# A change to a kernel

A Trainium2 kernel in Tile. Each change is traced through the code before it is run; then its result is given, and at the end why.

## The inputs

From the reference program:

~~~python
D_MODEL = 1024
BATCH = 1
SEQ = 1024
DEPTH = 2
N_MIXERS = 2
N_A_LAYERS = (DEPTH + N_MIXERS - 1) // N_MIXERS
N_B_LAYERS = DEPTH // N_MIXERS
D_FF = 4 * D_MODEL
RMS_EPS = 1e-6
ROPE_THETA = 10000.0
N_MOD = 6
D_RNN = 1280
LRU_BLOCKS = 5
LRU_BLOCK = D_RNN // LRU_BLOCKS
CONV_WIDTH = 4
LRU_C = 8.0
N_HEADS = 16
HEAD_DIM = D_MODEL // N_HEADS
KV_DIM = HEAD_DIM
IDX_HEADS = 8
IDX_DIM = 64
TOPK_MAX = 256
Q_BLOCK = 128
B_WIDTHS = (N_HEADS * HEAD_DIM, KV_DIM, KV_DIM, IDX_HEADS * IDX_DIM, IDX_DIM, IDX_HEADS)
B_IN = sum(B_WIDTHS)
B_SPLITS = tuple(int(v) for v in np.cumsum(B_WIDTHS)[:-1])
kernel_name = "hybrid_rglru_dsa_adaln_trunk"
_drawn_inputs = setup_inputs
def setup_inputs(seed: int = 0) -> dict:
    key = jax.random.key(seed)
    ks = iter(jax.random.split(key, 32))
    f32 = jnp.float32
    def nrm(shape, scale):
        return jax.random.normal(next(ks), shape, f32) * scale
    x = nrm((BATCH, SEQ, D_MODEL), 1.0)
    c = nrm((BATCH, D_MODEL), 1.0)
    norm_mix_g = 1.0 + nrm((DEPTH, D_MODEL), 0.02)
    norm_ffn_g = 1.0 + nrm((DEPTH, D_MODEL), 0.02)
    ada_w = nrm((DEPTH, D_MODEL, N_MOD * D_MODEL), D_MODEL ** -0.5)
    ada_b = nrm((DEPTH, N_MOD * D_MODEL), 0.01)
    a_w_in = nrm((N_A_LAYERS, D_MODEL, 2 * D_RNN), D_MODEL ** -0.5)
    a_conv_w = nrm((N_A_LAYERS, CONV_WIDTH, D_RNN), CONV_WIDTH ** -0.5)
    a_conv_b = nrm((N_A_LAYERS, D_RNN), 0.01)
    a_gate_r_w = nrm((N_A_LAYERS, LRU_BLOCKS, LRU_BLOCK, LRU_BLOCK), LRU_BLOCK ** -0.5)
    a_gate_r_b = nrm((N_A_LAYERS, D_RNN), 0.01)
    a_gate_i_w = nrm((N_A_LAYERS, LRU_BLOCKS, LRU_BLOCK, LRU_BLOCK), LRU_BLOCK ** -0.5)
    a_gate_i_b = nrm((N_A_LAYERS, D_RNN), 0.01)
    a_pow = jax.random.uniform(next(ks), (N_A_LAYERS, D_RNN), f32, 0.9, 0.999)
    s = a_pow ** (1.0 / LRU_C)
    a_lambda = jnp.log(s) - jnp.log1p(-s)
    a_w_out = nrm((N_A_LAYERS, D_RNN, D_MODEL), D_RNN ** -0.5)
    b_w_in = nrm((N_B_LAYERS, D_MODEL, B_IN), D_MODEL ** -0.5)
    b_q_norm_g = 1.0 + nrm((N_B_LAYERS, HEAD_DIM), 0.02)
    b_k_norm_g = 1.0 + nrm((N_B_LAYERS, KV_DIM), 0.02)
    b_w_out = nrm((N_B_LAYERS, N_HEADS * HEAD_DIM, D_MODEL), (N_HEADS * HEAD_DIM) ** -0.5)
    ffn_w1 = nrm((DEPTH, D_MODEL, D_FF), D_MODEL ** -0.5)
    ffn_w2 = nrm((DEPTH, D_FF, D_MODEL), D_FF ** -0.5)
    return {"x": x, "c": c, "norm_mix_g": norm_mix_g, "norm_ffn_g": norm_ffn_g,
            "ada_w": ada_w, "ada_b": ada_b, "a_w_in": a_w_in, "a_conv_w": a_conv_w,
            "a_conv_b": a_conv_b, "a_gate_r_w": a_gate_r_w, "a_gate_r_b": a_gate_r_b,
            "a_gate_i_w": a_gate_i_w, "a_gate_i_b": a_gate_i_b, "a_lambda": a_lambda,
            "a_w_out": a_w_out, "b_w_in": b_w_in, "b_q_norm_g": b_q_norm_g,
            "b_k_norm_g": b_k_norm_g, "b_w_out": b_w_out, "ffn_w1": ffn_w1, "ffn_w2": ffn_w2}
def setup_inputs(seed=0):
    import zlib
    import numpy as np
    out = dict(_drawn_inputs(seed))
    spreads = {}
    factors = {'norm_mix_g': 3.127,
     'norm_ffn_g': 3.694,
     'a_conv_b': 3.728,
     'a_gate_r_b': 8.0,
     'a_gate_i_b': 8.0,
     'b_q_norm_g': 24.32,
     'b_k_norm_g': 29.172}
    for name, (base, spread) in spreads.items():
        noise = np.random.default_rng([zlib.crc32(name.encode()), seed]).standard_normal(out[name].shape)
        drawn = base * np.exp(spread * noise) if base else spread * noise
        out[name] = __import__('jax').numpy.asarray(drawn.astype(out[name].dtype))
    for name, factor in factors.items():
        out[name] = (out[name] * factor).astype(out[name].dtype)
    return out
~~~

## The kernel

This version passes the check below. Parts that the changes do not touch are left out, as marked.

~~~python
from contextlib import ExitStack
import numpy as np
import concourse.bass as bass
import concourse.tile as tile
from concourse import mybir
from concourse.masks import make_identity
FT = mybir.dt.float32
FR = mybir.dt.float32r
BF = mybir.dt.bfloat16
I32 = mybir.dt.int32
AF = mybir.ActivationFunctionType
OP = mybir.AluOpType
AX = mybir.AxisListType
S = 1024
D = 1024
KT = 8
HT = 512
P = 128
FF = 4096
DR = 1280
NBLK = 5
EPS = 1e-6
NEG = -1e30
FLAG = -3e38
DEAD = -1e38
TOPK = 256
GELU_C = 0.7978845608028654
ROPE_INV = [
# ... lines 29 to 36 left out
INS = ["x", "c", "norm_mix_g", "norm_ffn_g", "ada_w", "ada_b", "a_w_in", "a_conv_w", "a_conv_b",
       "a_gate_r_w", "a_gate_r_b", "a_gate_i_w", "a_gate_i_b", "a_lambda", "a_w_out", "b_w_in",
       "b_q_norm_g", "b_k_norm_g", "b_w_out", "ffn_w1", "ffn_w2"]
class Norm:
    def __init__(self, T, h):
        self.T, self.h = T, h
    def sq(self, kt):
        T, nc = self.T, self.T.nc
        x = T.x[self.h, kt]
        if kt == 0:
            self.acc = T.nlong()
            nc.scalar.activation(self.acc, x, AF.Square)
        else:
            sq = T.nshort()
            nc.scalar.activation(sq, x, AF.Square)
            nc.vector.tensor_tensor(self.acc, self.acc, sq, op=OP.add)
    def sq_all(self):
        for kt in range(KT):
            self.sq(kt)
    def stat(self, sums=None):
        T, nc = self.T, self.T.nc
        if sums is None:
            sums = T.ps()[:, 0:4]
            for c in range(4):
                nc.tensor.matmul(sums[:, c:c + 1], self.acc[:, c * P:(c + 1) * P], T.ones[:, 0:1],
                                 start=True, stop=True)
        r = T.small([P, 4], "rs")
        nc.vector.tensor_scalar(r, sums, 1.0 / D, EPS, op0=OP.mult, op1=OP.add)
        r2 = T.small([P, 4], "rs")
        nc.gpsimd.tensor_tensor(r2, r, T.mhalf[:, 0:4], op=OP.pow)
        self.dg = T.nlong()
        for c in range(4):
            nc.vector.tensor_scalar(self.dg[:, c * P:(c + 1) * P], T.ident, r2[:, c:c + 1], None, op0=OP.mult)
    def bc(self, keep=None):
        T, nc = self.T, self.T.nc
        ps = T.ps() if keep is None else T.pd()[:, 0]
        nc.tensor.matmul(ps, T.ones, self.dg, start=True, stop=True)
        if keep is not None:
            self.rstd = keep
            nc.scalar.copy(self.rstd, ps)
        else:
            self.rstd = ps
    def apply1(self, kt, A, sh, first=False):
        T, nc = self.T, self.T.nc
        t = T.nshort()
# ... lines 82 to 86 left out
            nc.scalar.activation(t, t, AF.Identity, bias=b, scale=a)
            nc.vector.tensor_tensor(hl, t, hh.bitcast(FT), op=OP.subtract)
        else:
            nc.vector.tensor_tensor(t, T.x[self.h, kt], self.rstd, op=OP.mult)
            nc.vector.tensor_scalar(t, t, a, b, op0=OP.mult, op1=OP.add)
            nc.scalar.copy(hh, t)
            nc.gpsimd.tensor_tensor(hl, t, hh.bitcast(FT), op=OP.subtract)
        return hh, hl
    def apply(self, A, sh):
        return [self.apply1(kt, A, sh) for kt in range(KT)]
class FFN:
    NP = FF // 256
    def __init__(self, T, l, g2, hx, tail):
        self.T, self.l, self.g2, self.hx, self.tail = T, l, g2, hx, tail
        self.W1, self.W2, self.H = {}, {}, {}
    def load1(self, p):
        T, w1 = self.T, self.T.i["ffn_w1"]
        self.W1[p] = [T.weights(w1[self.l, q * 512:(q + 1) * 512, p * 256:(p + 1) * 256]
                                .rearrange("(k p) c -> p k c", p=P), [4, 256]) for q in range(2)]
    def load2(self, p, c):
        T, w2 = self.T, self.T.i["ffn_w2"]
        self.W2[p, c] = T.weights(w2[self.l, 2 * p * P:(2 * p + 2) * P, c * 512:(c + 1) * 512]
                                  .rearrange("(j p) c -> p j c", p=P), [2, 512])
    def f1(self, p, h, square="dve", mid={}):
        T, nc = self.T, self.T.nc
        pd = T.pd()
        for kt in range(KT):
            if kt in mid:
                mid[kt]()
            wh, wl = self.W1[p][kt // 4]
            for j in range(2):
                s = slice(j * P, (j + 1) * P)
                T.mm3(pd[:, j], (wh[:, kt % 4, s], wl[:, kt % 4, s]), self.hx[h][kt], kt == 0, kt == KT - 1)
        for j in range(2):
            r = T.tmp("r")
            nc.scalar.activation(r, pd[:, j], AF.Relu)
            if square == "dve":
                nc.vector.tensor_tensor(r, r, r, op=OP.mult)
            else:
                nc.scalar.activation(r, r, AF.Square)
            qh, ql = T.hidR(), T.hidR()
            nc.scalar.copy(qh, r)
            nc.any.tensor_tensor(ql, r, qh.bitcast(FT), op=OP.subtract)
            self.H[p, h, j] = (qh, ql)
            T.pump()
    def f2(self, ps_, h, m0=0, m1=KT, load=False):
        T, nc = self.T, self.T.nc
        kk = [(p, j) for p in ps_ for j in range(2)]
        for m in range(m0, m1):
            if load and m % 4 == 0:
                for p in ps_:
                    self.load2(p, m // 4)
            ps = T.ps()
            s = slice(m % 4 * P, (m % 4 + 1) * P)
            for k, (p, j) in enumerate(kk):
                wh, wl = self.W2[p, m // 4]
                T.mm3(ps, (wh[:, j, s], wl[:, j, s]), self.H[p, h, j], k == 0, k == len(kk) - 1)
            xt = T.x[h, m]
            nc.vector.scalar_tensor_tensor(xt, ps, self.g2[:, m:m + 1], xt, op0=OP.mult, op1=OP.add)
            if ps_[-1] == self.NP - 1:
                self.tail(h, m)
            T.pump()
    def single(self, h, p0=0, mid={}, done=0):
        NP = self.NP
        for p in range(p0, min(p0 + 4, NP)):
            if p >= p0 + done:
                self.load1(p)
                self.f1(p, h, "act", mid)
        for p in range(p0, NP, 2):
            self.f2([p, p + 1], h, load=True)
            for q in (p + 4, p + 5):
                if q < NP:
                    self.load1(q)
                    self.f1(q, h, "act", mid)
class Trunk:
    def __init__(self, ctx, tc, ins, out):
        self.ctx, self.tc, self.nc = ctx, tc, tc.nc
        self.i, self.out = ins, out
        nc = self.nc
        self.const = ctx.enter_context(tc.tile_pool(name="const", bufs=1))
        self.wp = ctx.enter_context(tc.tile_pool(name="wp", bufs=5))
        self.smp = ctx.enter_context(tc.tile_pool(name="smp", bufs=6))
        self.np = ctx.enter_context(tc.tile_pool(name="np", bufs=3))
        self.act = ctx.enter_context(tc.tile_pool(name="act", bufs=54))
        self.psum = ctx.enter_context(tc.tile_pool(name="psum", bufs=8, space=bass.MemoryType.PSUM))
        self.dram = ctx.enter_context(tc.tile_pool(name="dram", bufs=1, space=bass.MemoryType.DRAM))
        self.tp = None
        self.n = 0
        self.x, self.xd = {}, {}
        self.fill = []
        self.fillpe = []
        self.bg, self.rate, self.due = None, 1, 0
        self.lo = [1]
        self.ada_late = []
        self.ident = self.const.tile([P, P], FT, name="ident")
        make_identity(nc, self.ident)
        self.identR = self.const.tile([P, P], FR, name="identR")
        nc.vector.tensor_copy(self.identR, self.ident)
        self.ones = self.const.tile([P, P], FT, name="ones")
        nc.vector.memset(self.ones, 1.0)
        self.mhalf = self.const.tile([P, 32], FT, name="mhalf")
        nc.vector.memset(self.mhalf, -0.5)
    def nm(self, s):
        self.n += 1
        return f"{s}{self.n}"
    def ps(self):
        return self.psum.tile([P, 512], FT, name=self.nm("ps"), tag="ps", bufs=4)
    def pd(self):
        return self.psum.tile([P, 2, 512], FT, name=self.nm("pd"), tag="pd", bufs=2)
    def tile(self):
        return self.act.tile([P, HT], FT, name=self.nm("a"), tag="a")
    def tileR(self):
        return self.act.tile([P, HT], FR, name=self.nm("a"), tag="a")
    def tmp(self, s="t"):
        return self.tp.tile([P, HT], FT, name=self.nm(s), tag="t")
    def tmpR(self, s="t"):
        return self.tp.tile([P, HT], FR, name=self.nm(s), tag="t")
    def nlong(self):
        return self.np.tile([P, HT], FT, name=self.nm("nl"), tag="nl", bufs=4)
    def nshort(self):
        return self.np.tile([P, HT], FT, name=self.nm("ns"), tag="ns")
    def hidR(self):
        return self.tmpR("hid") if self.layer == 0 or self.hidpool else self.tileR()
    def small(self, shape, tag):
        return self.smp.tile(shape, FT, name=self.nm(tag), tag=tag)
    def pepump(self, n=1):
        for _ in range(n):
            if self.fillpe:
                self.fillpe.pop(0)()
    def mix(self, w=1):
        self.due += w * self.rate
        while self.due >= 1 and self.bg is not None:
            self.due -= 1
            if next(self.bg, self) is self:
                self.bg = None
    def finish(self):
        for _ in self.bg or ():
            pass
        self.bg = None
    def pump(self, n=1):
        for _ in range(n):
            if self.fill:
                self.fill.pop(0)()
    def drain(self):
        while self.fill:
            self.fill.pop(0)()
    def weights(self, srcs, shape):
        nc = self.nc
        raw = self.wp.tile([P] + shape, FT, name=self.nm("raw"), tag="raw", bufs=3)
        if not isinstance(srcs, list):
            srcs = [(Ellipsis, srcs)]
        for idx, src in srcs:
            nc.sync.dma_start(raw if idx is Ellipsis else raw[idx], src)
        wh = self.wp.tile([P] + shape, FR, name=self.nm("wh"), tag="wh")
        wl = self.wp.tile([P] + shape, FR, name=self.nm("wl"), tag="wl")
        nc.scalar.copy(wh, raw)
        self.lo.append(self.lo.pop(0))
        eng = nc.gpsimd if self.lo[-1] else nc.vector
        eng.tensor_tensor(wl, raw, wh.bitcast(FT), op=OP.subtract)
        return wh, wl
    def mm3(self, out, w, x, start, stop):
        pe = self.nc.tensor
        (wh, wl), (xh, xl) = w, x
        pe.matmul(out, wh, xh, start=start, stop=False)
        pe.matmul(out, wh, xl, start=False, stop=False)
        pe.matmul(out, wl, xh, start=False, stop=stop)
    def params(self):
        nc, i = self.nc, self.i
        self.col = self.const.tile([P, 224], FT, name="col")
# ... lines 256 to 262 left out
        q.dma_start(t2[32:72, 0:P], i["a_conv_w"].rearrange("l w (k p) -> (l w k) p", p=P))
        for a, n in enumerate(["a_conv_b", "a_gate_r_b", "a_gate_i_b", "a_lambda"]):
            q.dma_start(t2[72 + 10 * a:82 + 10 * a, 0:P], i[n].rearrange("l (k p) -> (l k) p", p=P))
        ps = self.ps()
# ... lines 267 to 269 left out
        nc.vector.tensor_copy(col[:, 0:216], ps[:, 0:216])
        self.ada_b = lambda l, j: col[:, 8 + l * 48 + j * 8:8 + l * 48 + j * 8 + 8]
        self.gmix = lambda l: col[:, 104 + l * 8:112 + l * 8]
        self.gffn = lambda l: col[:, 120 + l * 8:128 + l * 8]
        self.convw = lambda w, k: col[:, 136 + w * 10 + k:137 + w * 10 + k]
        self.convb = lambda k: col[:, 176 + k:177 + k]
        th = self.small([P, 8], "th")
        nc.scalar.activation(th, col[:, 0:8], AF.Tanh, scale=0.5)
        self.cond = self.const.tile([P, 8], FT, name="cond")
        nc.vector.scalar_tensor_tensor(self.cond, th, 1.0, col[:, 0:8], op0=OP.add, op1=OP.mult)
        nc.vector.tensor_scalar(self.cond, self.cond, 0.5, None, op0=OP.mult)
    def lru_params(self):
        nc, col = self.nc, self.col
        hb = self.const.tile([P, 20], FT, name="hb")
        nc.vector.tensor_scalar(hb, col[:, 186:206], 0.5, None, op0=OP.mult)
        self.hbr = lambda k: hb[:, k:k + 1]
        self.hbi = lambda k: hb[:, 10 + k:11 + k]
        lam = col[:, 206:216]
        v = nc.vector
# ... lines 289 to 303 left out
        sp = self.const.tile([P, 20], FT, name="sp")
# ... lines 305 to 307 left out
        v.tensor_scalar(sp[:, 10:20], acc, -4.0, None, op0=OP.mult)
        self.sp = lambda k: sp[:, k:k + 1]
        self.nsp = lambda k: sp[:, 10 + k:11 + k]
    def ada_fill(self, chunks):
        todo = []
        for c in chunks:
            macs, fin = self.ada(*c)
            todo += macs[:3] + self.ada_late + macs[3:]
            self.ada_late = [fin]
        self.fill += todo + [lambda: None] * 3 + self.ada_late
        self.ada_late = []
    def ada(self, l, j, gain=None):
        nc = self.nc
        m = self.const.tile([P, KT], FT, name=f"mod{l}{j}")
        self.mod[l, j] = m
        st = {}
        def mac(k):
            if k == 0:
                st["acc"] = [self.tile(), self.tile()]
            s = self.cond[:, k:k + 1]
            for c in range(2):
                r = self.tile()
# ... lines 330 to 336 left out
        def fin():
            t = self.small([P, KT], "adat")
            for c in range(2):
                ps = self.ps()
# ... lines 341 to 346 left out
            else:
                t2 = self.small([P, KT], "adat")
                nc.vector.tensor_tensor(t2, t, self.ada_b(l, j), op=OP.add)
                nc.vector.scalar_tensor_tensor(m, t2, 1.0, gain, op0=OP.add, op1=OP.mult)
        return [lambda k=k: mac(k) for k in range(KT)], fin
    def load_x(self, h, pool):
        tk = {}
        for t in range(4):
            r = (h * 4 + t) * P
            tk[t] = pool.tile([P, D], FT, name=self.nm("st"), tag="st")
            self.nc.sync.dma_start(tk[t], self.i["x"][0, r:r + P])
        return lambda t, kt: tk[t] if kt is None else tk[t][:, kt * P:(kt + 1) * P]
    def turn_x(self, h, tk):
        nc = self.nc
        for kt in range(KT):
            ps = self.ps()
            for t in range(4):
                nc.tensor.transpose(ps[:, t * P:(t + 1) * P], tk(t, kt), self.ident)
            self.x[h, kt] = self.tile()
            nc.vector.tensor_copy(self.x[h, kt], ps)
    def startup(self, pool, norm, normb):
        nc, V, A = self.nc, self.nc.vector, self.nc.scalar
        A0 = self.mod[0, 1] = self.const.tile([P, KT], FT, name="mod01")
        S0 = self.mod[0, 0] = self.const.tile([P, KT], FT, name="mod00")
        def raw():
            return pool.tile([P, D], FT, name=self.nm("st"), tag="st")
# ... lines 373 to 378 left out
        self.turn_x(0, tk)
        norm.stat(ss)
        norm.bc(keep=self.nlong())
        pd = [self.pd(), self.pd()]
        acc = [pd[0][:, 0], pd[0][:, 1], pd[1][:, 0], pd[1][:, 1], self.ps(), self.ps()]
        wt, ad = {}, {}
        def load(kt):
            c0 = kt * P
            a = []
            for k in (0, 4):
                r = raw()
                rv = r.rearrange("p (k e c) -> p k e c", k=4, e=2)
                for e, j in enumerate((1, 0)):
                    nc.sync.dma_start(rv[:, :, e], self.i["ada_w"][0, k * P:(k + 4) * P, j * D + c0:j * D + c0 + P]
                                      .rearrange("(k p) c -> p k c", p=P))
                a.append(r)
            ad[kt] = a
            w = raw()
            for q, f in enumerate((0, DR, 256)):
                nc.sync.dma_start(w[:, q * 256:(q + 1) * 256], self.i["a_w_in"][0, c0:c0 + P, f:f + 256])
            wt[kt] = w
        sums = {}
        def mac(kt):
            s = pool.tile([P, 2 * P], FT, name=self.nm("ma"), tag="ma", bufs=2)
            for k in range(KT):
                c = self.cond[:, k:k + 1]
                v = ad[kt][k // 4][:, (k % 4) * 256:(k % 4 + 1) * 256]
                if k == 0:
                    V.tensor_scalar(s, v, c, None, op0=OP.mult)
                else:
                    V.scalar_tensor_tensor(s, v, c, s, op0=OP.mult, op1=OP.add)
            sums[kt] = s
        def cols(kt):
            ps = self.ps()
            for e in range(2):
                nc.tensor.transpose(ps[:, e * P:(e + 1) * P], sums[kt][:, e * P:(e + 1) * P], self.ident)
            t = self.small([P, 2], "mt")
            V.tensor_reduce(t, ps[:, 0:256].rearrange("p (e k) -> p e k", e=2), axis=AX.X, op=OP.add)
            k = slice(kt, kt + 1)
            V.tensor_tensor(S0[:, k], t[:, 1:2], self.ada_b(0, 0)[:, k], op=OP.add)
            t2 = self.small([P, 1], "mt2")
            V.tensor_tensor(t2, t[:, 0:1], self.ada_b(0, 1)[:, k], op=OP.add)
            V.scalar_tensor_tensor(A0[:, k], t2, 1.0, self.gmix(0)[:, k], op0=OP.add, op1=OP.mult)
        h = []
        for kt in range(KT):
            load(kt)
        mac(0)
        cols(0)
        for kt in range(KT):
            h.append(norm.apply1(kt, A0, S0, first=True))
            wh = self.wp.tile([P, 768], FR, name=self.nm("wh"), tag="wh")
            wl = self.wp.tile([P, 768], FR, name=self.nm("wl"), tag="wl")
            A.copy(wh, wt[kt][:, 0:768])
            nc.gpsimd.tensor_tensor(wl, wt[kt][:, 0:768], wh.bitcast(FT), op=OP.subtract)
            if kt + 1 < KT:
                mac(kt + 1)
            for f in range(6):
                if f == 3 and kt + 1 < KT:
                    cols(kt + 1)
                s = slice(f * P, (f + 1) * P)
                self.mm3(acc[f], (wh[:, s], wl[:, s]), h[kt], kt == 0, kt == KT - 1)
        tk = self.load_x(1, pool)
        ss = self.small([P, 4], "rs")
        for t in range(4):
            A.activation(raw(), tk(t, None), AF.Square, accum_out=ss[:, t:t + 1])
        self.turn_x(1, tk)
        normb.stat(ss)
        return h, (acc[0:2], acc[2:4], acc[4:6])
    def mixer0(self, hx, g1, tail, first, plan):
# ... lines 448 to 450 left out
        halo = self.const.tile([P, 10, 3], FT, name="halo")
        last = self.const.tile([P, 10], FT, name="hlast")
        def wcols(c0):
            return [self.weights(w_in[0, q * 512:(q + 1) * 512, c0:c0 + 256].rearrange("(k p) c -> p k c", p=P),
                                 [4, 256]) for q in range(2)]
        def proj(W, h):
            pd = self.pd()
            pss = [pd[:, 0], pd[:, 1]]
            for kt in range(KT):
                wh, wl = W[kt // 4]
                for j in range(2):
                    s = slice(j * P, (j + 1) * P)
                    self.mm3(pss[j], (wh[:, kt % 4, s], wl[:, kt % 4, s]), hx[h][kt], kt == 0, kt == KT - 1)
            return pss
        def conv(u, h, pss=None):
# ... lines 466 to 485 left out
        def gate(u, h, pss=None):
            pss = pss or proj(wcols(DR + u * 256), h)
            for j in range(2):
                s = self.tmp("g2")
                A.activation(s, pss[j], AF.Square)
                V.tensor_scalar(s, s, 0.044715, 1.0, op0=OP.mult, op1=OP.add)
                V.tensor_tensor(s, s, pss[j], op=OP.mult)
                A.activation(s, s, AF.Tanh, scale=GELU_C)
                V.scalar_tensor_tensor(s, s, 1.0, pss[j], op0=OP.add, op1=OP.mult)
                gt[u, j] = s
# ... lines 496 to 534 left out
        def oproj(u, h):
            W = [self.weights(w_out[0, (2 * u + j) * P:(2 * u + j + 1) * P, :], [D]) for j in range(2)]
            for m in range(KT):
                ps = self.ps()
                s = slice(m * P, (m + 1) * P)
                for j in range(2):
                    wh, wl = W[j]
                    self.mm3(ps, (wh[:, s], wl[:, s]), Y[u, h, j], j == 0, j == 1)
                xt = self.x[h, m]
                V.scalar_tensor_tensor(xt, ps, g1()[:, m:m + 1], xt, op0=OP.mult, op1=OP.add)
                if u == NBLK - 1:
                    tail(h, m)
        conv(0, 0, first[0])
        gate(0, 0, first[1])
        conv(1, 0, first[2])
        for k, step in enumerate(plan):
            if callable(step):
                step()
            else:
                {"c": conv, "g": gate, "l": lru, "o": oproj}[step[0]](int(step[1]), int(step[2]))
            self.pump(2 if k < 3 else 1)
    def l1_consts(self):
        nc, pool = self.nc, self.l1p
        self.K = [[self.tileR()] for k in range(4)]
        self.Vt = pool.tile([P, 8, P], FR, name="Vt")
        self.wi = pool.tile([P, 8, 8], FT, name="wi")
        self.qtab = [pool.tile([P, 8, 64], FT, name=f"qtab{k}") for k in range(2)]
        cm = pool.tile([P, 256], BF, name="cm")
        nc.gpsimd.memset(cm, 0.0)
        nc.gpsimd.affine_select(cm[:, 128:256], cm[:, 128:256], pattern=[[-1, P]], base=0, channel_multiplier=1,
                                compare_op=OP.is_ge, fill=NEG)
        self.mask = {0: cm[:, 128:256], 1: cm}
        self.rstd_b = pool.tile([P, HT], FT, name="rstd_b")
        self.ktab = {}
        gq = pool.tile([P, 64], FT, name="gq")
        gk = pool.tile([P, 64], FT, name="gk")
# ... lines 571 to 574 left out
        def load_base():
            base = [self.tile(), self.tile()]
            for b, n in zip(base, ("rope_c", "rope_s")):
                nc.scalar.dma_start(b.rearrange("p (t d) -> p t d", d=64),
                                    self.i[n].rearrange("(t p) d -> p t d", p=P))
            return base
        def fold(dst, b, g, k, t0, n):
            bv = b.rearrange("p (t d) -> p t d", d=64)[:, t0:t0 + n]
            if k == 0:
                gb = g.rearrange("p (o d) -> p o d", o=1).to_broadcast([P, n, 64])
                nc.vector.tensor_tensor(dst, bv, gb, op=OP.mult)
            else:
                for e in range(2):
                    gb = g[:, 32 - 32 * e:64 - 32 * e].rearrange("p (o d) -> p o d", o=1).to_broadcast([P, n, 32])
                    s = slice(32 * e, 32 * e + 32)
                    nc.vector.tensor_tensor(dst[:, :, s], bv[:, :, s], gb, op=OP.mult)
        def ktabs(h, base):
            for k in range(2):
                t = self.tile()
                tv = t.rearrange("p (t e d) -> p t e d", t=4, e=2)
                fold(tv[:, :, 0], base[k], gk, k, 4 * h, 4)
                nc.gpsimd.tensor_copy(tv[:, :, 1], base[k].rearrange("p (t d) -> p t d", d=64)[:, 4 * h:4 * h + 4])
                self.ktab[k, h] = tv
        def second_half():
            for k in self.K:
                k.append(self.tileR())
            ktabs(1, load_base())
        self.second_half = second_half
# ... lines 603 to 606 left out
    def rope(self, x, C, Sn, n):
        V = self.nc.vector
        s = self.tile()[:, 0:n * 64].rearrange("p (n d) -> p n d", d=64)
        V.tensor_tensor(s[:, :, 0:32], x[:, :, 32:64], Sn[:, :, 0:32], op=OP.mult)
        V.tensor_tensor(s[:, :, 32:64], x[:, :, 0:32], Sn[:, :, 32:64], op=OP.mult)
        V.tensor_tensor(x, x, C, op=OP.mult)
        V.tensor_tensor(x, x, s, op=OP.add)
        return x
    def proj_tok(self, hx, t, W, n):
        ps = self.ps()
# ... lines 617 to 627 left out
    def b_cols(self, pieces):
        n = sum(b - a for a, b in pieces)
        W = []
        for q in range(4):
            srcs, o = [], 0
            for a, b in pieces:
                src = self.i["b_w_in"][0, q * 256:(q + 1) * 256, a:b].rearrange("(k p) c -> p k c", p=P)
                srcs.append(((slice(None), slice(None), slice(o, o + b - a)), src))
                o += b - a
            W.append(self.weights(srcs, [2, n]))
        return W, n
    def rstd_cols(self, ss, n, div):
        V = self.nc.vector
        r, y, t = (self.small([P, n], "rq") for _ in range(3))
        V.tensor_scalar(r, ss, 1.0 / div, EPS, op0=OP.mult, op1=OP.add)
        yi = y.bitcast(I32)
        V.tensor_scalar(yi, r.bitcast(I32), 1, None, op0=OP.arith_shift_right)
        V.tensor_scalar(yi, yi, -1, 0x5F3759DF, op0=OP.mult, op1=OP.add)
        for _ in range(3):
            V.scalar_tensor_tensor(t, y, -0.5, y, op0=OP.mult, op1=OP.mult)
            V.tensor_tensor(t, t, r, op=OP.mult)
            V.scalar_tensor_tensor(y, t, 1.5, y, op0=OP.add, op1=OP.mult)
        return y
    def split_heads(self, r, nh, parity):
        nc = self.nc
        out = []
        for g in range(nh // 4):
            rv = r.rearrange("p (i e) d -> p e i d", e=2)[:, g] if parity else r[:, 4 * g:4 * g + 4]
            z = self.tileR()
            zv = z.rearrange("p (i e) -> p i e", i=4)
            nc.scalar.copy(zv[:, :, 0:64], rv)
            nc.gpsimd.tensor_tensor(zv[:, :, 64:128], rv, zv[:, :, 0:64].bitcast(FT), op=OP.subtract)
            out.append(z)
        return out
    def turn4(self, z, dst):
        nc = self.nc
        ps = self.ps()
        for b in range(4):
            nc.tensor.transpose(ps.bitcast(FR)[:, b * P:(b + 1) * P], z[:, b * P:(b + 1) * P], self.identR)
        if isinstance(dst, list):
            for b in range(4):
                nc.scalar.copy(dst[b], ps[:, b * P:(b + 1) * P])
        else:
            nc.scalar.copy(dst, ps)
    def kv_steps(self, h, hx):
        nc, V, A, G = self.nc, self.nc.vector, self.nc.scalar, self.nc.gpsimd
        W = []
        def step(t):
            if not W:
                W.extend(self.b_cols([(1024, 1280), (1664, 1736)]))
            ps = yield from self.proj_tok(hx, t, *W)
            A.copy(self.Vt[:, t, 0:64], ps[:, 64:128])
            V.tensor_tensor(self.Vt[:, t, 64:128], ps[:, 64:128], self.Vt[:, t, 0:64].bitcast(FT), op=OP.subtract)
            V.tensor_scalar(self.wi[:, t], ps[:, 320:328], 8.0 ** -0.5 * 0.125, None, op0=OP.mult)
            if t >= 2:
                self.qi[t] = self.tile()
                A.copy(self.qi[t][:, 0:128], ps[:, 128:256])
            kk = self.smp.tile([P, 2, 64], FT, name=self.nm("kk"), tag="kk", bufs=2)
            ss = self.small([P, 1], "ss")
            A.activation(kk[:, 0], ps[:, 0:64], AF.Square, accum_out=ss)
            rs = self.rstd_cols(ss, 1, 64)
            A.copy(kk[:, 1], ps[:, 256:320])
            A.activation(kk[:, 0], ps[:, 0:64], AF.Identity, scale=rs)
            r = self.rope(kk, self.ktab[0, h][:, t % 4], self.ktab[1, h][:, t % 4], 2)
            z = self.tileR()
            zv = z.rearrange("p (l e u d) -> p l e u d", l=2, e=2, u=2)
            for u in range(2):
                A.copy(zv[:, 0, :, u], r)
                G.tensor_tensor(zv[:, 1, :, u], r, zv[:, 0, :, u].bitcast(FT), op=OP.subtract)
            dst = [k[t // 4][:, (t % 4) * P:(t % 4 + 1) * P] for k in self.K]
            return [lambda: self.turn4(z, dst)]
        return [lambda t=t: step(t) for t in range(4 * h, 4 * h + 4)]
    def qi_steps(self, h, hx):
        A = self.nc.scalar
        W = []
        def step(t):
            if not W:
                W.extend(self.b_cols([(1280, 1664)]))
            ps = yield from self.proj_tok(hx, t, *W)
            A.copy(self.qi[t][:, 128:512], ps[:, 0:384])
            Ci = self.ktab[0, h][:, t % 4, 1:2].to_broadcast([P, 8, 64])
            Si = self.ktab[1, h][:, t % 4, 1:2].to_broadcast([P, 8, 64])
            r = self.rope(self.qi[t].rearrange("p (n d) -> p n d", d=64), Ci, Si, 8)
            zs = self.split_heads(r, 8, False)
            self.qiT[t] = [self.tileR(), self.tileR()]
            return [lambda z=z, d=d: self.turn4(z, d) for z, d in zip(zs, self.qiT[t])]
        return [lambda t=t: step(t) for t in range(max(2, 4 * h), 4 * h + 4)]
    def q_group(self, h, g, hx):
        nc, V, A, pe = self.nc, self.nc.vector, self.nc.scalar, self.nc.tensor
        W, _ = self.b_cols([(512 * g, 512 * g + 512)])
        ps = [self.ps() for _ in range(4)]
        for kt in range(KT):
            hh, hl = hx[kt]
            a, b = W[kt // 2][0][:, kt % 2], W[kt // 2][1][:, kt % 2]
            for t in range(4):
                s = slice(t * P, (t + 1) * P)
                pe.matmul(ps[t], hh[:, s], a, start=kt == 0, stop=False)
                pe.matmul(ps[t], hh[:, s], b, start=False, stop=False)
                pe.matmul(ps[t], hl[:, s], a, start=False, stop=kt == KT - 1)
            yield
        ss = self.small([P, 32], "ssq")
        q = []
# ... lines 730 to 735 left out
        for t in range(4):
            T = 4 * h + t
# ... lines 738 to 740 left out
            r = self.rope(q[t], self.qtab[0][:, T:T + 1].to_broadcast([P, 8, 64]),
                          self.qtab[1][:, T:T + 1].to_broadcast([P, 8, 64]), 8)
            zs = self.split_heads(r, 8, True)
            for p in range(2):
                self.qT[T, g, p] = self.tileR()
            def turn(p, T=T, zs=zs):
                self.turn4(zs[p], self.qT[T, g, p])
                self.turned.add((T, g, p))
            out.append([lambda p=p, turn=turn: turn(p) for p in range(2)])
        return out
    def idx_steps(self, t):
        nc, V, A = self.nc, self.nc.vector, self.nc.scalar
        L = (t + 1) * P
        def step(hd):
            if hd == 0:
                self.sc[t] = self.scp.tile([P, L], FT, name=f"sc{t}")
            sc = self.sc[t]
            q = self.qiT[t][hd // 4][:, (hd % 4) * P:(hd % 4 + 1) * P]
            ps = self.ps2(L)
            for c0 in range(0, L, 512):
                n = min(512, L - c0)
                nc.tensor.matmul(ps[:, c0:c0 + n], q, self.K[1][c0 // 512][:, 0:n], start=True, stop=False)
                nc.tensor.matmul(ps[:, c0:c0 + n], q, self.K[3][c0 // 512][:, 0:n], start=False, stop=True)
            w = self.wi[:, t, hd:hd + 1]
            if hd == 0:
                V.tensor_scalar(sc, ps[:, 0:L], 0.0, w, op0=OP.max, op1=OP.mult)
            else:
                for c0 in range(0, L, 512):
                    n = min(512, L - c0)
                    r = self.tmp("ir")
                    A.activation(r[:, 0:n], ps[:, c0:c0 + n], AF.Relu)
                    V.scalar_tensor_tensor(sc[:, c0:c0 + n], r[:, 0:n], w, sc[:, c0:c0 + n], op0=OP.mult, op1=OP.add)
            if hd == 7:
                nc.gpsimd.affine_select(sc[:, t * P:L], sc[:, t * P:L], pattern=[[-1, P]], base=0,
                                        channel_multiplier=1, compare_op=OP.is_ge, fill=DEAD)
        return [lambda hd=hd: step(hd) for hd in range(8)]
    def ps2(self, L):
        return self.ps() if L <= 512 else self.pd().rearrange("p a b -> p (a b)")
    def topk_steps(self, t):
        nc, V = self.nc, self.nc.vector
        sc = self.sc[t]
        L = (t + 1) * P
        self.mask[t] = sc
        def step():
            m8 = self.small([P, 8], "m8")
            V.max(m8, sc)
            V.match_replace(sc, m8, sc, FLAG)
        def fin():
            V.tensor_scalar(sc, sc, 2 * DEAD, NEG, op0=OP.is_gt, op1=OP.mult)
        return [step] * (TOPK // 8) + [fin]
    def attention(self, h, before=None):
        nc, V, A, G, pe = self.nc, self.nc.vector, self.nc.scalar, self.nc.gpsimd, self.nc.tensor
        units = [(t, g, p) for g in range(2) for t in range(4 * h, 4 * h + 4) for p in range(2)]
        O = {}
        self.OT = [(self.tileR(), self.tileR()) for _ in range(KT)]
        st = {}
        wide = h == 1
        slots = 10 if wide else 8
        step = 1 if wide else 2
        heads = [(u, i) for u in units for i in range(0, 4, step)]
        def qk(u, i0):
            t, g, p = u
            L = (t + 1) * P
            mk = self.mask[t]
            if i0 == 0 and before:
                before(u)
            while u not in self.turned:
                self.turn_next()
            pd = self.pd()
            mx = self.small([P, step], "mx")
            sl = []
            for e in range(step):
# ... lines 813 to 815 left out
                for c0 in range(0, L, 512):
                    n = min(512, L - c0)
                    pe.matmul(ps[:, c0:c0 + n], q, self.K[0][c0 // 512][:, 0:n], start=True, stop=False)
                    pe.matmul(ps[:, c0:c0 + n], q, self.K[2][c0 // 512][:, 0:n], start=False, stop=True)
                if wide:
                    s = self.wp.tile([P, S], FT, name=self.nm("s"), tag=("wh", "wl")[i % 2])
# ... lines 822 to 839 left out
        def turn(u, kt):
            ps = self.ps()
            for i in range(4):
                pe.transpose(ps[:, i * P:(i + 1) * P], st[u, i][:, kt * P:(kt + 1) * P], self.ident)
            ph, pl = self.np.tile([P, HT], FR, name=self.nm("nl"), tag="nl", bufs=4), self.tmpR("pl")
            A.copy(ph, ps)
            V.tensor_tensor(pl, ps, ph.bitcast(FT), op=OP.subtract)
            st[u, "p", kt] = (ph, pl)
        def pv(u, kt):
# ... lines 849 to 851 left out
            ps = st[u, "pv"]
            ph, pl = st.pop((u, "p", kt))
            pe.matmul(ps, self.Vt[:, kt], ph, start=kt == 0, stop=False)
            pe.matmul(ps, self.Vt[:, kt], pl, start=False, stop=kt == t)
            if kt < t:
                return
            if p == 0:
                O[t, g] = self.tile()
# ... lines 860 to 869 left out
        def cost(u):
            return 4 if wide or u[0] >= 2 else u[0] + 1
        done, live, self.units = 0, 0.0, 0
        pvq = []
        for k, u in enumerate(units):
            nk = u[0] + 1
            for kt in range(nk):
                want = 4 * k + 4 * kt / nk + 6 if wide else len(heads) * step
                while done * step < want and done < len(heads) and live + cost(heads[done][0]) * step / 4 <= slots:
                    live += cost(heads[done][0]) * step / 4
                    qk(*heads[done])
                    done += 1
                    self.mix(step / 2)
                turn(u, kt)
                self.mix()
                pvq.append((u, kt))
                if len(pvq) > 2:
                    pv(*pvq.pop(0))
                    self.mix()
            live -= cost(u)
            self.units = k + 1
            self.pump()
        while pvq:
            pv(*pvq.pop(0))
    def out_weights(self, g, ch):
        return [self.weights(self.i["b_w_out"][0, q * 256:(q + 1) * 256, ch * 512:(ch + 1) * 512]
                             .rearrange("(k p) c -> p k c", p=P), [2, 512]) for q in (2 * g, 2 * g + 1)]
    def proj_out(self, h, g1, g, tail=None):
        for ch in range(2):
            W = self.out_weights(g, ch)
            for mi in range(4):
                m = 4 * ch + mi
                ps = self.ps()
                s = slice(mi * P, (mi + 1) * P)
                for k in range(4):
                    wh, wl = W[k // 2]
                    self.mm3(ps, (wh[:, k % 2, s], wl[:, k % 2, s]), self.OT[4 * g + k], k == 0, k == 3)
                    yield
                xt = self.x[h, m]
                self.nc.vector.scalar_tensor_tensor(xt, ps, g1[:, m:m + 1], xt, op0=OP.mult, op1=OP.add)
                if tail:
                    tail(h, m)
    def spill(self, h, m):
        if (h, m) not in self.xd:
            self.xd[h, m] = self.dram.tile([P, HT], FT, name=f"xd{h}{m}")
        self.nc.sync.dma_start(self.xd[h, m], self.x[h, m])
    def reload(self, h):
        for m in range(KT):
            self.x[h, m] = self.tile()
            self.nc.sync.dma_start(self.x[h, m], self.xd[h, m])
    def store(self, h):
        nc = self.nc
        for t in range(4):
            for c in range(2):
                ps = self.ps()
                for b in range(4):
                    nc.tensor.transpose(ps[:, b * P:(b + 1) * P], self.x[h, 4 * c + b][:, t * P:(t + 1) * P],
                                        self.ident)
                o = self.tmp("o")
                (nc.scalar.copy if (t + c) % 2 else nc.vector.tensor_copy)(o, ps)
                r = h * 4 + t
                (nc.scalar if h == 0 else nc.sync).dma_start(
                    self.out[0, r * P:(r + 1) * P, c * 512:(c + 1) * 512], o)
    def run(self):
        tc = self.tc
        mod = self.mod = {}
        N = {}
        hm, hf = {}, {}
        def pool(st, name, bufs):
            return st.enter_context(tc.tile_pool(name=name, bufs=bufs))
        def sqs(key):
            def tail(h, m):
                if m == 0:
                    N[key, h] = Norm(self, h)
                N[key, h].sq(m)
            return tail
        def none(h, m):
            pass
        turns = []
        def steps(fs, lag=2):
            run(feed(fs, lag))
        def run(gen):
            for _ in gen:
                pass
        def feed_q(h, g, hx):
            turns.extend((yield from self.q_group(h, g, hx)))
        def feed(fs, lag=2):
            for f in fs:
                turns.append((yield from f()))
                while len(turns) > lag:
                    turn_next()
                yield
        def turn_next():
            for g in turns.pop(0):
                g()
        def flush():
            while turns:
                turn_next()
        self.turn_next, self.turned = turn_next, set()
        NJ = 8
        sq1 = sqs("m1")
        def tail(h, m):
            sq1(h, m)
            self.spill(h, m)
        self.layer = 0
        N["m0", 0], N["m0", 1] = Norm(self, 0), Norm(self, 1)
        with ExitStack() as st:
            hm[0], first = self.startup(pool(st, "start", 9), N["m0", 0], N["m0", 1])
        F = FFN(self, 0, None, hf, None)
        with ExitStack() as st:
            self.tp = pool(st, "tmp0", 19)
            self.lru_params()
            macs, fin = self.ada(0, 2)
            self.fill += macs + [fin]
            self.ada_fill([(0, 4, self.gffn(0)), (0, 3), (0, 5)])
            self.pump(4)
            def nB():
                N["m0", 1].bc()
                hm[1] = N["m0", 1].apply(mod[0, 1], mod[0, 0])
            def nA():
                N["f0", 0].bc()
                hf[0] = N["f0", 0].apply(mod[0, 4], mod[0, 3])
            def f1(p):
                self.drain()
                F.load1(p)
                F.f1(p, 0)
            def f1b():
                def bcB():
                    N["f0", 1].bc()
                    hf[1] = N["f0", 1].apply(mod[0, 4], mod[0, 3])
                F.load1(1)
                F.f1(1, 0, mid={4: lambda: N["f0", 1].stat(), 6: bcB})
            plan = ["g10", "l00", "l10", "c20", "o00", "g20", "o10", "l20",
                    "c30", "g30", "o20", "l30", nB, "c40", "g40", "o30", "l40",
                    "c01", "g01", "o40", "l01", "c11", "g11", "o01", "l11", "c21", "g21", "o11", "l21",
                    lambda: N["f0", 0].stat(), "c31", "g31", "c41", "o21", "l31", "g41", "l41", nA, "o31",
                    lambda: f1(0), "o41", f1b]
            self.mixer0(hm, lambda: mod[0, 2], sqs("f0"), first, plan)
            self.drain()
            F.g2, F.tail = mod[0, 5], tail
            self.ada_fill([(1, 1, self.gmix(1)), (1, 0), (1, 2), (1, 4, self.gffn(1)), (1, 3), (1, 5)])
            F.load2(0, 0), F.load2(0, 1)
            F.f1(0, 1), F.f1(1, 1)
            for p in range(NJ):
                if p:
                    F.load2(p, 0), F.load2(p, 1)
                for h in range(2):
                    F.f2([p], h)
                if p + 2 < NJ:
                    F.load1(p + 2)
                    F.f1(p + 2, 0), F.f1(p + 2, 1)
            self.drain()
            F.single(0, NJ)
        self.layer = 1
        l1 = self.ctx.enter_context(ExitStack())
        self.l1p = pool(l1, "l1", 1)
        self.scp = self.l1p
        with ExitStack() as st:
            self.tp = pool(st, "tmpt", 12)
            self.hidpool = self.tp
            self.qi, self.qiT, self.qT, self.sc = {}, {}, {}, {}
            hm[0] = []
            def start():
                N["m1", 0].bc()
                hm[0] += N["m1", 0].apply(mod[1, 1], mod[1, 0])
                self.l1_consts()
            def idx(t):
                flush()
                for f in self.idx_steps(t):
                    f()
                self.fill += self.topk_steps(t)
            N["m1", 0].stat()
            F.load1(NJ)
            F.f1(NJ, 1)
            start()
            blocks = [lambda: steps(self.kv_steps(0, hm[0]), 4),
                      lambda: (flush(), steps(self.qi_steps(0, hm[0]), 4)),
                      lambda: idx(2), lambda: idx(3), lambda: None,
                      lambda: (flush(), run(feed_q(0, 0, hm[0])))]
            for p in range(NJ, F.NP):
                if p + 1 < F.NP:
                    F.load1(p + 1)
                    F.f1(p + 1, 1)
                F.load2(p, 0), F.load2(p, 1)
                F.f2([p], 1)
                if blocks:
                    blocks.pop(0)()
            self.hidpool = None
            self.lo = [1, 0]
            N["m1", 1].stat()
            for k, _ in enumerate(feed_q(0, 1, hm[0])):
                if k == 3:
                    N["m1", 1].bc(keep=self.rstd_b)
                    hm[1] = N["m1", 1].apply(mod[1, 1], mod[1, 0])
                    self.second_half()
            self.drain()
            def background():
                yield from feed(self.kv_steps(1, hm[1]), 2)
                yield from feed(self.qi_steps(1, hm[1]), 2)
                flush()
                self.reload(0)
                while self.units < 8 + 1:
                    yield
                yield from self.proj_out(0, mod[1, 2], 0)
            self.bg, self.rate = background(), 1
            self.attention(0)
            self.finish()
            flush()
        with ExitStack() as st:
            self.scp = pool(st, "sc", 1)
            self.tp = pool(st, "tmp1", 5)
            self.lo = [0]
            run(self.proj_out(0, mod[1, 2], 1, sqs("f1")))
            N["f1", 0].stat()
            idx(4), idx(5)
            N["f1", 0].bc()
            hf[0] = N["f1", 0].apply(mod[1, 4], mod[1, 3])
            idx(6), idx(7)
            def tail1(h, m):
                if m == 0:
                    self.reload(1)
                if m == 3:
                    hm[2] = N["m1", 1].apply(mod[1, 1], mod[1, 0])
            self.lo = [1]
            FFN(self, 1, mod[1, 5], hf, tail1).single(0)
            self.lo = [1, 0]
            run(feed_q(1, 0, hm[2]))
            run(feed_q(1, 1, hm[2]))
            self.lo = [1]
            self.store(0)
            flush()
            def before(u):
                t = u[0]
                while len(self.fill) > 33 * (7 - t):
                    self.pump()
            self.attention(1, before)
            self.reload(1)
            run(self.proj_out(1, mod[1, 2], 0))
            run(self.proj_out(1, mod[1, 2], 1, sqs("f1")))
            N["f1", 1].stat()
            N["f1", 1].bc()
            hf[1] = N["f1", 1].apply(mod[1, 4], mod[1, 3])
            FFN(self, 1, mod[1, 5], hf, none).single(1)
            self.store(1)
def _rope_tables():
    ang = np.arange(S, dtype=np.float32)[:, None] * np.asarray(ROPE_INV, dtype=np.float32)[None, :]
    c, s = np.cos(ang.astype(np.float64)), np.sin(ang.astype(np.float64))
    return (np.concatenate([c, c], axis=1).astype(np.float32),
            np.concatenate([-s, s], axis=1).astype(np.float32))
def build(nc, aps, out):
    with tile.TileContext(nc) as tc:
        with ExitStack() as ctx:
            Trunk(ctx, tc, aps, out).run()
def kernel(**inputs):
    import concourse.bacc as _bacc
    from concourse.bass_utils import run_bass_kernel_spmd as _run
    nc = _bacc.Bacc("TRN2", target_bir_lowering=False, num_devices=1, dynamic_dma_scratch_size=1024)
    cos, sin = _rope_tables()
    arrays, aps = {}, {}
    for name in INS + ["rope_c", "rope_s"]:
        a = np.ascontiguousarray({"rope_c": cos, "rope_s": sin}[name] if name.startswith("rope") else inputs[name])
        arrays[f"in_{name}_dram"] = a
        aps[name] = nc.dram_tensor(f"in_{name}_dram", a.shape, mybir.dt.from_np(a.dtype), kind="ExternalInput").ap()
    out = nc.dram_tensor("out_0_dram", (1, S, D), FT, kind="ExternalOutput").ap()
    build(nc, aps, out)
    r = _run(nc, [arrays], core_ids=[0])
    return r.results[0]["out_0_dram"]
~~~

## The check

Each version is built for the chip and then run in the instruction-level simulator with its race detector on. The run must end, and the outputs must be finite and agree with the reference within bounds. A version can fail by a data race, a semaphore race, a deadlock, NaN or inf, wrong values, a read of memory that it has not written, or a refusal by the build. The simulator fills memory that was never written with NaN and refuses most reads of bytes that still belong to an earlier tile. Tile gives a tile its slot at its first write; tiles of one tag take their slots in the order in which the code first writes them, while other ready work may be reordered; a deadlock over slots is found when the kernel is built.

## Change 1, to the kernel above

~~~diff
--- before.py
+++ after.py
@@ -129,10 +129,13 @@
             nc.any.tensor_tensor(ql, r, qh.bitcast(FT), op=OP.subtract)
             self.H[p, h, j] = (qh, ql)
             T.pump()
-    def f2(self, ps_, h, m0=0, m1=KT, load=False):
+    def f2(self, ps_, h, load=False):
+        for _ in self.f2_steps(ps_, h, load):
+            pass
+    def f2_steps(self, ps_, h, load=False):
         T, nc = self.T, self.T.nc
         kk = [(p, j) for p in ps_ for j in range(2)]
-        for m in range(m0, m1):
+        for m in range(KT):
             if load and m % 4 == 0:
                 for p in ps_:
                     self.load2(p, m // 4)
@@ -146,18 +149,18 @@
             if ps_[-1] == self.NP - 1:
                 self.tail(h, m)
             T.pump()
-    def single(self, h, p0=0, mid={}, done=0):
+            yield
+    def single(self, h, p0=0, p1=NP):
         NP = self.NP
         for p in range(p0, min(p0 + 4, NP)):
-            if p >= p0 + done:
-                self.load1(p)
-                self.f1(p, h, "act", mid)
-        for p in range(p0, NP, 2):
+            self.load1(p)
+            self.f1(p, h, "act")
+        for p in range(p0, p1, 2):
             self.f2([p, p + 1], h, load=True)
             for q in (p + 4, p + 5):
                 if q < NP:
                     self.load1(q)
-                    self.f1(q, h, "act", mid)
+                    self.f1(q, h, "act")
 class Trunk:
     def __init__(self, ctx, tc, ins, out):
         self.ctx, self.tc, self.nc = ctx, tc, tc.nc
@@ -1046,24 +1049,28 @@
                       lambda: (flush(), steps(self.qi_steps(0, hm[0]), 4)),
                       lambda: idx(2), lambda: idx(3), lambda: None,
                       lambda: (flush(), run(feed_q(0, 0, hm[0])))]
-            for p in range(NJ, F.NP):
-                if p + 1 < F.NP:
-                    F.load1(p + 1)
-                    F.f1(p + 1, 1)
-                F.load2(p, 0), F.load2(p, 1)
-                F.f2([p], 1)
+            for p in range(NJ, F.NP - 1):
+                F.load1(p + 1)
+                F.f1(p + 1, 1)
+                if p < F.NP - 2:
+                    F.load2(p, 0), F.load2(p, 1)
+                    F.f2([p], 1)
                 if blocks:
                     blocks.pop(0)()
             self.hidpool = None
             self.lo = [1, 0]
-            N["m1", 1].stat()
-            for k, _ in enumerate(feed_q(0, 1, hm[0])):
-                if k == 3:
-                    N["m1", 1].bc(keep=self.rstd_b)
-                    hm[1] = N["m1", 1].apply(mod[1, 1], mod[1, 0])
-                    self.second_half()
+            run(feed_q(0, 1, hm[0]))
             self.drain()
             def background():
+                for p in (F.NP - 2, F.NP - 1):
+                    F.load2(p, 0), F.load2(p, 1)
+                    yield from F.f2_steps([p], 1)
+                N["m1", 1].stat()
+                for _ in range(4):
+                    yield
+                N["m1", 1].bc(keep=self.rstd_b)
+                hm[1] = N["m1", 1].apply(mod[1, 1], mod[1, 0])
+                self.second_half()
                 yield from feed(self.kv_steps(1, hm[1]), 2)
                 yield from feed(self.qi_steps(1, hm[1]), 2)
                 flush()
@@ -1079,36 +1086,45 @@
             self.scp = pool(st, "sc", 1)
             self.tp = pool(st, "tmp1", 5)
             self.lo = [0]
-            run(self.proj_out(0, mod[1, 2], 1, sqs("f1")))
+            heads = []
+            for t in (4, 5):
+                heads += self.idx_steps(t) + [lambda t=t: self.fill.extend(self.topk_steps(t))]
+            for k, _ in enumerate(self.proj_out(0, mod[1, 2], 1, sqs("f1"))):
+                if k % 2 and heads:
+                    heads.pop(0)()
+                    self.pump()
+            while heads:
+                heads.pop(0)()
             N["f1", 0].stat()
-            idx(4), idx(5)
+            idx(6)
             N["f1", 0].bc()
             hf[0] = N["f1", 0].apply(mod[1, 4], mod[1, 3])
-            idx(6), idx(7)
+            idx(7)
             def tail1(h, m):
-                if m == 0:
-                    self.reload(1)
-                if m == 3:
-                    hm[2] = N["m1", 1].apply(mod[1, 1], mod[1, 0])
+                pass
             self.lo = [1]
-            FFN(self, 1, mod[1, 5], hf, tail1).single(0)
+            F = FFN(self, 1, mod[1, 5], hf, tail1)
+            F.single(0, 0, F.NP - 2)
+            self.reload(1)
+            hm[2] = N["m1", 1].apply(mod[1, 1], mod[1, 0])
             self.lo = [1, 0]
             run(feed_q(1, 0, hm[2]))
             run(feed_q(1, 1, hm[2]))
             self.lo = [1]
-            self.store(0)
-            flush()
             def before(u):
                 t = u[0]
                 while len(self.fill) > 33 * (7 - t):
                     self.pump()
+            self.bg, self.rate = F.f2_steps([F.NP - 2, F.NP - 1], 0, True), 1
             self.attention(1, before)
+            self.finish()
             self.reload(1)
             run(self.proj_out(1, mod[1, 2], 0))
             run(self.proj_out(1, mod[1, 2], 1, sqs("f1")))
             N["f1", 1].stat()
             N["f1", 1].bc()
             hf[1] = N["f1", 1].apply(mod[1, 4], mod[1, 3])
+            self.store(0)
             FFN(self, 1, mod[1, 5], hf, none).single(1)
             self.store(1)
 def _rope_tables():
~~~

### Trace

1. The hunks, in order.
 - `f2` becomes a wrapper over the generator `f2_steps`, which yields once per `m`. It touches tag `ps`, the weight tags `raw`/`wh`/`wl`, and `x`.
 - `single` loses `mid`/`done` and gains `p1=NP`.
 - Layer-0 FFN tail: the f2 of p=14 and 15 for h=1, the `m1` norm, `hm[1]` and `second_half` move into `background()`. Tags `t`, `nl`, `ps`, `pd` and `a` are touched.
 - `idx_steps` of t=4,5 are interleaved with `proj_out(0, ..., 1)`. Tags `pd` and `t`, and the `sc` tiles.
 - Layer-1 FFN of h=0 stops at p=14. Its last f2 runs as `self.bg` in `attention(1)`. Tags `wh`, `wl`, `ps` and `a`.
 - `store(0)` moves after the last norm; one `flush()` goes.

2. Generator and names. `p1=NP` is evaluated in the class body after `NP = FF // 256`, so it is 16. `F.single(0, NJ)` runs p=8..14 in pairs as before. `F.single(0, 0, 14)` runs f2 on (0,1)..(12,13). Its q=p+4,p+5 reach 14 and 15 at p=10, so H[14] and H[15] exist before `f2_steps([14, 15], 0, True)`. `F` is rebound only after `finish()` has exhausted `background()`. These close.

3. Layer-0 loop. p=8..14 gives seven trips and six `blocks`; p=14 only computes f1(15). H[14] and H[15] hold 8 of the 12 `t` slots of `tmpt`. `background` runs `load2`, then 8 steps for each p. The x tiles, `N["m1", 1]` and `spill` are reached through `tail` at p=15, before `stat`, `bc` and `apply`. `xd[1, m]` is written before the later `reload(1)`. Producers precede readers.

4. Does the `nl` tag (4 slots) overflow in attention(0)? `acc` is made at step 9 of the background, before the first `turn`. At a `turn` up to three `ph` are live (pvq of 2, plus the new one), plus `acc` or `dg`: 4. `acc` is released by the `stat` matmuls before `dg` is needed. It fits.

5. Could the H tiles in `t` deadlock narrow attention? The narrow score allocation is among the left-out lines of `attention`. If it uses `t`, with up to 8 slots by `slots`, nine qk calls and their `mix` carry all of p=14 and m=0 of p=15, and f2 does not read a score tile. H[14] can then be freed without those scores, and `turn` of a one-block unit frees its score by transposes alone. No cycle follows from the printed lines.

6. Interleaved idx. `proj_out` yields 2·4·4 = 32 times, so 16 of the 18 `heads` run inside it and the `while` runs two more. `topk_steps(t)` is called only after its hd==7. `qiT` is complete by the end of the preceding `flush()`. For t=4,5, L is 640 and 768, so `ps2` takes `pd`, not the `ps` held by `proj_out`. Closed.

7. Layer-1 act tiles at `apply`: K 8, x[0] 8, H 8, x[1] 8 and hm[2] up to 16 make 48 of 54, if `apply1` uses this tag (its lines are left out). The x[1] tiles go before q_group grows. `store(0)` later reads x[0] after `finish()`, so values are complete. Closed.

8. The weights in `attention(1)` meet the score tiles: `s = self.wp.tile([P, S], ... tag=("wh", "wl")[i % 2])`, 5 slots per tag. `slots = 10` lets scores alone fill both tags. Does `f2_steps(..., load=True)` fit? `step` is 1, so qk calls `mix(0.5)`; turn and pv call `mix()`. Take `due` = 0 at entry; step 11 checks that.
 - First unit t=4, nk=5; at kt=0 `want` is 6. qk1 makes s1 (`wh`), qk2 makes s2 (`wl`) and starts m=0: W(14,0) and W(15,0), two `wh` and two `wl`. qk4 runs m=1, qk6 runs m=2. `wh` order: s1, W, W, s3, s5, which is 5. Full, but fits.
 - turn(kt=0) runs m=3, the last reader of these W.
 - kt=1: `want` = 6.8, so qk7 makes s7 (`wh`) in a slot of W(14,0); due is 0.5. turn(kt=1) gives 1.5, and m=4 loads W(14,1) and W(15,1). `wh` now holds s1, s3, s5, s7 and W(14,1). W(15,1) has no slot.

9. What frees a `wh` slot? s1 and s3 belong to unit 0. Each `turn(u, kt)` reads `st[u, i]`, and the last is kt=4. (The assignment of `st[u, i]` is left out; the tag choice and `slots` point to s itself.) s5 and s7 are released even later. So through the scores W(15,1) waits for turn(kt=4); the fifth holder, W(14,1), is freed only after m=7 has read it. Being later in code is not by itself a deadlock, since Tile may reorder ready work, so the `ps` tag must be checked.

10. `ps` has 4 slots, first-written in code order. From m=4:
 - m=4 starts its sum with W(14,1) and cannot stop without W(15,1): its slot is held.
 - kt=2: `want` = 7.6, so qk8 adds 0.5 to 0.5 and m=5 runs: held.
 - turn(kt=2) takes a slot and can release it; its mix runs m=6: held.
 - pvq reaches 3, so pv(kt=0) first writes `st[u, "pv"]`, which accumulates until `kt == t` = 4: held.
 - Its mix runs m=7, which needs a fifth slot, and turn(kt=3) comes after m=7 in the tag.
 The held slots are m=4, m=5, m=6 and pv. The first three wait for W(15,1); pv waits for turns 3 and 4; those wait for `ps`; W(15,1) waits for turn 4 or for m=7's reads of W(14,1), and m=7 waits for `ps` too. That is a cycle, and reordering cannot break it because first writes of a tag keep code order. The same `ps` ring would not clog if all eight steps ran before the scores accumulated.

11. Is `due` zero at entry? `mix` adds to `due` even with `bg` None, and `finish` does not reset it. attention(0) makes 32 qk mixes, 40 turn mixes and 38 pv mixes: 110, all whole. The background yields 16 + 4, then eight token steps, then 32 from `proj_out`. The yields of `proj_tok` are left out. At eight per token, matching the per-kt yield in `q_group`, it is 20 + 72 + 32 = 124 > 110, so `bg` outlives attention(0) and `due` is 0. With far fewer yields it ends early and a backlog of `due` would run all eight f2 steps after s1; `wh` then holds s1 plus 4 weights, 5, and no cycle appears. This is the open point.

12. The added reads elsewhere have writers, and the removed `flush()` is covered because qk calls `turn_next` until `u` is in `turned`. The only fault found is the slot cycle of `wh` and `ps` in attention(1), which the build would find. It rests on `due` being near zero at entry, the likelier reading. Forecast: deadlock over slots at build, with a pass as the alternative.

Verdict before the run: it deadlocks (chance of passing: 34 in 100).

### Result

The version deadlocked.

~~~text
DeadlockException: Deadlock detected!
Tile wh3430_16307 (needed by I-16309, InstTensorCopy from kernel.py::245) is waiting for a slot of tag 'wh' of pool 'wp' (bufs=5); all of that tag's slots are held by s3367_16104, s3387_16163, s3401_16210, s3419_16281, wh3427_16301.
Tile raw4171_18730 (needed by I-18731, InstDMACopy from kernel.py::242) is waiting for a slot of tag 'raw' of pool 'wp' (bufs=3); all of that tag's slots are held by raw3429_16305, raw4161_18662, raw4164_18668.
Tile ps3448_16389 (needed by I-16390, InstMatmult from kernel.py::253) is waiting for a slot of tag 'ps' of pool 'psum' (bufs=4); all of that tag's slots are held by ps3432_16311, ps3440_16343, ps3445_16369, ps3447_16386.
If the tiles on a line above must be live at the same time, raise bufs= for their tag or give some of them another tag.
  line 1150, in kernel: build(nc, aps, out)
  line 1136, in build: with tile.TileContext(nc) as tc:
~~~

## Trying a fix

Steps 8 to 10 found it: `wh3430` is W(15,1), shut out by four scores and `wh3427`, W(14,1); `ps3448` is the fifth `ps`, after three sums and pv. While `bg` lives, scores must leave two slots per weight tag.

~~~diff
--- before.py
+++ after.py
@@ -879,5 +879,6 @@
             for kt in range(nk):
                 want = 4 * k + 4 * kt / nk + 6 if wide else len(heads) * step
-                while done * step < want and done < len(heads) and live + cost(heads[done][0]) * step / 4 <= slots:
+                while (done * step < want and done < len(heads) and live + cost(heads[done][0]) * step / 4
+                       <= (6 if wide and self.bg is not None else slots)):
                     live += cost(heads[done][0]) * step / 4
                     qk(*heads[done])
~~~

Six live heads put three scores in each of `wh` and `wl`; two weights per tag make five. W(15,1) then waits only for the m=3 sums, so the `ps` ring moves. Each next unit still gets its four heads, and ten slots return once `bg` ends. The unverified part is what follows: `x[0]` stays live through attention, but the `a` count stays within 54. A fault there could have been hidden; a pass is likelier. Chance of passing: 82 in 100.

The patched version passed the check.

The run confirms that the patched version builds and agrees with the reference in the simulator; it was not run on a chip. The patch cures the slot cycle. It lowers the cap on live scores from ten to six while `bg` is alive and keeps the interleaving. The count for `a` rests partly on left-out lines; the build that passed shows only that its slots do not deadlock. Another place is the rate: step 10 notes that running all eight steps before the scores accumulate avoids the clog.

## Why change 1 failed

The rule comes from the check's text: tiles of one tag are first written in code order, so at least one holder of the full tag must be freed by work that does not stand behind the waiting tile, in its own tag or in another. Before the change `single(0)` finished every f2 before `attention(1, before)`, so no f2 weight was still to be loaded among the scores.

On a chip. The build stops while the instructions are being ordered, so no program exists and nothing reaches a chip.

The trace in hindsight. The trace's forecast was right, and steps 8 to 10 decided it. Step 11's 124 yields rested on the left-out `proj_tok`; the reported holders fit `due` at 0 on entry, which settles that doubt. Steps 5 and 7 rested partly on left-out lines, and so did step 9 on `st[u, i]`. The trace did not foresee the `raw` line. One of its holders, `raw3429`, is the raw tile of W(15,1), whose copy into `wh3430` waits in the same cycle. The patched version passed with the six-score cap in `attention` as its one hunk, which bears out the slot arithmetic.

To carry over. When work that loads weights is moved to run interleaved with code whose tiles share its tags, list the first writes of each shared tag in code order and check that, where a tag is full, at least one holder is freed by work that does not wait behind the waiting tile, in that tag or in another such as `ps`.
